# A change to a kernel

A Trainium2 kernel in raw Bass. Each change is traced through the code before it is run; then its result is given, and at the end why.

## The inputs

From the reference program:

~~~python
D_MODEL = 1024
BATCH = 1
SEQ = 128
DEPTH = 2
DEC_BATCH = 1
DEC_SEQ = 256
PAST_LEN = 128
GRID_W = 64
A_WIDTH = D_MODEL // 4
B_WIDTH = D_MODEL // 4
C_WIDTH = D_MODEL // 2
MIX_WIDTH = A_WIDTH + B_WIDTH + C_WIDTH
N_HEADS_ATTN = 8
HEAD_DIM = C_WIDTH // N_HEADS_ATTN
POOL_WINDOWS = (2, 4, 8, 16)
N_POOL_GROUPS = 4
POOL_GROUP_C = B_WIDTH // N_POOL_GROUPS
NA_ROWS_MAX = 8
NA_COLS = 16
NA_QB = NA_COLS
NA_KB = 2 * NA_COLS
PEER_HEADS = 8
PEER_KEYS = 128
PEER_EXPERTS = PEER_KEYS * PEER_KEYS
PEER_TOPK = 16
PEER_QDIM = 256
PEER_HALF = PEER_QDIM // 2
PEER_CHUNK = 128
IN_COLS = 3 * A_WIDTH + B_WIDTH + 3 * C_WIDTH
IN_SPLITS = [A_WIDTH, 2 * A_WIDTH, 3 * A_WIDTH, 3 * A_WIDTH + B_WIDTH,
             3 * A_WIDTH + B_WIDTH + C_WIDTH, 3 * A_WIDTH + B_WIDTH + 2 * C_WIDTH]
N_MOD = 6
EPS = 1e-6
NEG_INF = -1e30
kernel_name = 'hybrid_conv_pool_natten_peer_diffusion_step'
_drawn_inputs = setup_inputs
def setup_inputs(seed: int = 0) -> dict:
    key = jax.random.key(seed)
    ks = jax.random.split(key, 21)
    nrm = jax.random.normal
    f32 = jnp.float32
    D = D_MODEL
    return {
        'x_prompt': nrm(ks[0], (BATCH, SEQ, D), f32),
        'x_sample': nrm(ks[1], (DEC_BATCH, DEC_SEQ, D), f32),
        'c': nrm(ks[2], (DEC_BATCH, D), f32),
        'cache_k': nrm(ks[3], (DEC_BATCH, DEPTH, N_HEADS_ATTN, PAST_LEN, HEAD_DIM), f32),
        'cache_v': nrm(ks[4], (DEC_BATCH, DEPTH, N_HEADS_ATTN, PAST_LEN, HEAD_DIM), f32),
        'c_ctx': nrm(ks[5], (D,), f32),
        'norm1_g': 1.0 + 0.1 * nrm(ks[6], (DEPTH, D), f32),
        'norm2_g': 1.0 + 0.1 * nrm(ks[7], (DEPTH, D), f32),
        'w_ada': nrm(ks[8], (DEPTH, D, N_MOD * D), f32) * (0.5 * D ** -0.5),
        'b_ada': 0.02 * nrm(ks[9], (DEPTH, N_MOD * D), f32),
        'w_in': nrm(ks[10], (DEPTH, D, IN_COLS), f32) * D ** -0.5,
        'conv_w': nrm(ks[11], (DEPTH, 3, A_WIDTH), f32) * 3 ** -0.5,
        'pool_w': nrm(ks[12], (DEPTH, N_POOL_GROUPS, POOL_GROUP_C, POOL_GROUP_C), f32) * POOL_GROUP_C ** -0.5,
        'pool_scale': 1.0 + 0.1 * nrm(ks[13], (DEPTH, B_WIDTH), f32),
        'rpb': 0.1 * nrm(ks[14], (DEPTH, N_HEADS_ATTN, 2 * NA_ROWS_MAX - 1, 2 * NA_COLS - 1), f32),
        'w_out': nrm(ks[15], (DEPTH, MIX_WIDTH, D), f32) * MIX_WIDTH ** -0.5,
        'peer_wq': nrm(ks[16], (DEPTH, D, PEER_HEADS * PEER_QDIM), f32) * D ** -0.5,
        'peer_subkeys': nrm(ks[17], (DEPTH, PEER_HEADS, 2, PEER_KEYS, PEER_HALF), f32) * PEER_HALF ** -0.5,
        'peer_u': nrm(ks[18], (DEPTH, PEER_EXPERTS, D), f32) * D ** -0.5,
        'peer_v': nrm(ks[19], (DEPTH, PEER_EXPERTS, D), f32) * 0.5,
        'final_g': 1.0 + 0.1 * nrm(ks[20], (D,), f32),
    }
def setup_inputs(seed=0):
    import zlib
    import numpy as np
    out = dict(_drawn_inputs(seed))
    spreads = {}
    factors = {'rpb': 7.575}
    for name, (base, spread) in spreads.items():
        noise = np.random.default_rng([zlib.crc32(name.encode()), seed]).standard_normal(out[name].shape)
        drawn = base * np.exp(spread * noise) if base else spread * noise
        out[name] = __import__('jax').numpy.asarray(drawn.astype(out[name].dtype))
    for name, factor in factors.items():
        out[name] = (out[name] * factor).astype(out[name].dtype)
    return out
~~~

## The kernel

This version passes the check below. Parts that the changes do not touch are left out, as marked.

~~~python
from contextlib import ExitStack
import numpy as np
import concourse.bass as bass
from concourse import mybir
F32 = mybir.dt.float32
F32R = mybir.dt.float32r
U32 = mybir.dt.uint32
BF16 = mybir.dt.bfloat16
ALU = mybir.AluOpType
ACT = mybir.ActivationFunctionType
AX = mybir.AxisListType
P = 128
# ... lines 13 to 17 left out
TB = T // P
# ... lines 19 to 34 left out
PH, TOPK, NK = 8, 16, 128
HP = 2 * PH
# ... lines 37 to 39 left out
NEG = -3.0e38
ROW_ADA, ROW_G1, ROW_G2, ROW_PS, ROW_CONV, ROW_FG, NROWS = 0, 48, 56, 64, 66, 72, 80
SH1, SC1, GT1, SH2, SC2, GT2 = (KC * i for i in range(6))
C_ID, C_ONE, C_IOTA, C_TOK, C_RCNT = 0, 128, 256, 384, 392
NCONST = C_RCNT + 2 * T
N_ADA1, N_ADA2, N_IN, N_OUT, N_WQ = 8, 16, 10, 4, 8
N_MOD = 24
MOD_UNIT = 32
W_IN0 = (N_ADA1, 0)
W_ADA2 = (W_IN0[0] + N_IN, None)
W_OUT0 = (W_ADA2[0] + N_ADA2, N_IN)
W_WQ0 = tuple(n + N_OUT for n in W_OUT0)
W_SK0 = tuple(n + N_WQ for n in W_WQ0)
W_PER = tuple(n + 2 for n in W_SK0)
WR = 4
AR = 4
U_PER = NB // 2
V_PER = 2 * NG
SP_OUT0, SP_WQ0 = 2 * N_IN, 2 * (N_IN + N_OUT)
N_SPLIT = SP_WQ0 + 2 * N_WQ
assert all(n % WR == 0 for n in W_PER) and U_PER % WR == 0 and V_PER % WR == 0
FILLS = (W_PER[0] + U_PER + V_PER) // WR
ADA_TURN = 18
OUT_AHEAD = 21
# ... lines 64 to 71 stand in the diff
LATE_OUT = {0: (), 1: (0,), 2: (1,), 3: (2,), 4: (3, 4)}
# ... lines 73 to 78 stand in the diff
    def __init__(self, nc, ctx, name, per, credit=0):
        self.sem = ctx.enter_context(nc.semaphore(name))
        self.per, self.credit = per, credit
    def at(self, l, k):
        return l * self.per + (self.credit + k)
class Chain:
    def __init__(self, eng, sig, base, per):
        self.eng, self.sem, self.base, self.per, self.n = eng, sig.sem, base, per, 0
    def then(self, ins, passed=None):
        self.n += 1
        ins.then_inc(self.sem, 1)
        self.eng.wait_ge(self.sem, self.base + self.n)
        if passed is not None:
            self.eng.sem_inc(passed.sem, 1)
    def close(self):
        assert self.n == self.per, (self.n, self.per)
def build(nc, x_t, c_t, c_rows, vecs_t, w_ada, w_mod, w_in, w_out, w_q, subkeys_t, u_t, v_t, bias_t, pool_t, ck_t, cv_t, consts,
          y_n, k_t, v_n):
    ctx = ExitStack()
    place = [BASE]
    def at(name, shape, dtype=F32, offset=None):
        size = (2 if dtype == BF16 else 4) * int(np.prod(shape[1:]))
        if offset is None:
            offset = place[0]
            place[0] += -(-size // 32) * 32
        assert offset + size <= nc.sbuf_usable_end, (name, offset + size)
        return nc.alloc_sbuf_tensor_at(name, list(shape), dtype, offset=offset)
# ... lines 106 to 115 left out
    mods = (mods_0, at("mods_next", [P, 6 * KC, 2], offset=silu_at))
    gs = (gs_0, at("gs_next", [P, 2, KC, 2], offset=silu_at + 6 * KC * 2 * 4))
# ... lines 118 to 123 left out
    best = at("best", [P, PH, TOPK])
    best_iu = at("best_iu", [P, PH, TOPK], U32)
    part = at("part", [P, 2, PH, TOPK])
    split_end = place[0]
    gate_hi = at("gate_hi", [P, P], F32R, offset=split_end - 4 * (2 * PH * TOPK + 2 * PH * TOPK))
    gate_lo = at("gate_lo", [P, P], offset=split_end - 4 * (PH * TOPK + 2 * PH * TOPK))
# ... lines 130 to 155 left out
    vT = at("vT", [P, 4, T], offset=pr_at)
# ... lines 157 to 163 left out
    hidden_end = place[0]
    s_sb = at("s_sb", [P, HP, NK])
    s_all = at("s_all", [P, TB - 1, HP, NK])
    picked = at("picked", [P, 3, PH * TOPK])
    gsum = at("gsum", [P, 2, PH])
    one_a = at("one_a", [P, 4, P])
    one_b = at("one_b", [P, 4, P])
    top_s = at("top_s", [P, HP, TOPK])
    place[0] -= 4 * HP * TOPK
    two_b = [at("two_b", [P, 4, 2, P], F32R)]
    two_a = [at("two_a", [P, 4, P], F32R)]
    g_all = at("g_all", [P, NK, P])
    pq = at("pq", [P, HP, T], offset=place[0] - 4 * NK * P)
    h_at = BASE + 4 * C_RCNT + 4 * KC * T
    left = at("left", [P, HP, NK], offset=h_at)
    two_b.append(at("two_b_next", [P, 4, 2, P], F32R, offset=h_at))
    two_a.append(at("two_a_next", [P, 4, P], F32R, offset=h_at + 4 * 8 * P))
    pickT = at("pickT", [P, 3, P], offset=h_at + 4 * HP * NK)
    top_i = at("top_i", [P, HP, TOPK], offset=h_at + 4 * HP * NK + 12 * P)
    top_iu = at("top_iu", [P, HP, TOPK], U32, offset=h_at + 4 * HP * NK + 12 * P + 4 * HP * TOPK)
    place[0] = hidden_end
    v_hi = at("v_hi", [P, 4, 512], F32R)
    v_lo = at("v_lo", [P, 4, 512], F32R)
    w_hi = at("w_hi", [P, 2 * G, T], F32R)
    w_lo = at("w_lo", [P, 2 * G, T], F32R)
    w32 = at("w32", [P, 2, T])
    gate2 = at("gate2", [P, 2, G, T])
    act2 = at("act2", [P, 2, G, T], offset=h_at)
    acc = at("acc", [P, TB, D])
    c_b = at("c_b", [P, 2, D])
    mod_w = at("mod_w", [P, 2, 2, D])
    mod_p = at("mod_p", [P, D])
# ... lines 196 to 201 stand in the diff
    gate_dram = nc.dram_tensor("gate_scratch", (NK, P, T), F32).ap()
    row_dram = nc.dram_tensor("row_scratch", (1, 2 * D), F32).ap()
    act_dram = nc.dram_tensor("act_scratch", (NB, P, T), F32).ap()
    gate_cells = gate_dram.rearrange("a b (t o) -> (a b t) o", o=1)
    ident = cst[:, C_ID:C_ID + P]
    ones = cst[:, C_ONE:C_ONE + P]
    iota = cst[:, C_IOTA:C_IOTA + P]
    token = cst[:, C_TOK:C_TOK + 1]
    def S(name, per, credit=0):
        return Signal(nc, ctx, name, per, credit)
    const_ld = S("const_ld", 0)
    x_ld = S("x_ld", 0)
    c_ld = S("c_ld", 0)
    vec_ld = S("vec_ld", 0)
    silu_rdy = S("silu_rdy", 0)
    zero_rdy = S("zero_rdy", 0)
    w_ld = [S(f"w_ld{i}", 16 * FILLS) for i in range(WR)]
    mix_ld = S("mix_ld", 16)
    w_used = S("w_used", W_PER[0])
    sq_rdy = S("sq_rdy", 2 * KC)
    sum_mm = S("sum_mm", 2)
    var_rdy = S("var_rdy", 2)
    std_rdy = S("std_rdy", 2)
# ... lines 225 to 266 left out
    pq_mm = S("pq_mm", HP)
    pq_mul = S("pq_mul", HP, credit=4)
    pq_evac = S("pq_evac", HP, credit=2)
    sc_mm = S("sc_mm", 4 * TB)
    sc_evac = S("sc_evac", 4 * TB)
    route_ch = S("route_ch", ROUTE_STEPS * TB)
    gexp_in = S("gexp_in", TB)
    gexp_rdy = S("gexp_rdy", TB)
    pk_rdy = S("pk_rdy", GT)
    pk_mm = S("pk_mm", GT)
    pk_evac = S("pk_evac", GT)
    NQ = GT * GATE_STEPS
    one_rdy = S("one_rdy", NQ)
    gq_mm = S("gq_mm", NQ, credit=1)
    gq_evac = S("gq_evac", NQ, credit=1)
    ghi_rdy = S("ghi_rdy", GT)
    glw_rdy = S("glw_rdy", GT)
    hot_rdy = S("hot_rdy", NQ)
    two_rdy = S("two_rdy", NQ)
    tq_mm = S("tq_mm", NQ, credit=2)
    half_rdy = S("half_rdy", NQ)
    tq_evac = S("tq_evac", NQ, credit=2)
    g_st = [S(f"g_st{i}", 16 * GT, credit=16) for i in range(PIECES)]
    nought_rdy = S("nought_rdy", 0)
# ... lines 291 to 296 stand in the diff
    h_mm = S("h_mm", NB, credit=2)
    gelu_rdy = S("gelu_rdy", NB, credit=2)
    act_st = [S(f"act_st{i}", 16 * (NB // AR), credit=16) for i in range(AR)]
    ga_ld = [S(f"ga_ld{i}", 32 * (NG // 2)) for i in range(2)]
    w32_rdy = S("w32_rdy", NB)
    whi_rdy = S("whi_rdy", NB)
    wlo_rdy = S("wlo_rdy", NB)
    NV = 2 * NB
    vhi_rdy = S("vhi_rdy", NV)
    vlo_rdy = S("vlo_rdy", NV, credit=4 * G)
    v_mm = S("v_mm", NV, credit=4)
    ac_evac = S("ac_evac", 2)
    ah_evac = S("ah_evac", 1)
    xa_mm = S("xa_mm", KC)
    xa_evac = S("xa_evac", KC, credit=KC)
    y_st = S("y_st", 0)
    gt_st = S("gt_st", 0)
    fin_ld = S("fin_ld", 0)
    xt_mm = S("xt_mm", 0)
    xt_evac = S("xt_evac", 0)
    og_rdy = S("og_rdy", 0)
    xo2_rdy = S("xo2_rdy", 0)
    oq_rdy = S("oq_rdy", 0)
    ov_rdy = S("ov_rdy", 0)
# ... lines 321 to 333 left out
    pool_passed = S("pool_passed", 0)
# ... lines 335 to 382 left out
    def _(sp):
        for sig in g_st:
            sp.sem_inc(sig.sem, sig.credit)
        for sig in act_st:
            sp.sem_inc(sig.sem, sig.credit)
# ... lines 388 to 391 left out
        for l in range(DEPTH):
# ... lines 393 to 409 left out
            def store_gates(tb, piece):
                keys = slice(piece * (NK // PIECES), (piece + 1) * (NK // PIECES))
                sp.dma_start(gate_dram[keys, :, bass.ds(tb * P, P)].rearrange("a b t -> b a t"), g_all[:, keys]) \
                  .then_inc(g_st[piece].sem, 16)
# ... lines 414 to 417 left out
                sp.wait_ge(gelu_rdy.sem, gelu_rdy.at(l, 0) + (i * (2 * WR) + 2 * (s - WR)))
                for b in range(2):
                    p = 2 * ((s + 1) % 2) + b
                    sp.dma_start(act_dram[i * (2 * WR) + (2 * (s - WR - 1) + b)], act_h[:, p]) \
                      .then_inc(act_st[p].sem, 16)
            def more_u(i, gates_of=None, pieces=(), acts=True):
                for s in range(WR):
                    sp.wait_ge(ulo_rdy.sem, ulo_rdy.at(l, 0) + (i * (2 * WR) + 2 * (s + 1 - WR)))
                    load_u(i * WR + s, s)
                    if acts or s:
                        store_acts(i, s)
                    if s < len(pieces):
                        sp.wait_ge(ulo_rdy.sem, ulo_rdy.at(l, 0) + (i * (2 * WR) + 2 * (s + 1 - WR) + 1))
                        store_gates(gates_of, pieces[s])
            more_u(1, acts=False)
            more_u(2)
            def gates_made(tb):
                sp.wait_ge(gq_evac.sem, gq_evac.at(l, (tb - SCATTERED + 1) * GATE_STEPS))
                sp.sem_inc(sp_passed.sem, 1)
                sp.wait_ge(tq_evac.sem, tq_evac.at(l, (tb - SCATTERED + 1) * GATE_STEPS))
                sp.sem_inc(sp_passed.sem, 1)
            for turn in range(3, NB // 8):
                tb = max((b for b in range(SCATTERED, TB) if GATES_END[b] < turn), default=None)
                pieces = GATE_PIECES.get(turn - GATES_END[tb] - 1, ()) if tb is not None else ()
# ... lines 442 to 449 stand in the diff
                    sp.dma_start(dst[:, buf], src[bass.ds(g * G, G)].rearrange("b e t -> e b t")) \
                      .then_inc(ga_ld[buf].sem, 16)
            def load_v(g, half, slot):
                sp.dma_start(wring[:, slot].rearrange("p k n -> p (k n)"), v_t[l, g, half]).then_inc(w_ld[slot].sem, 16)
            for n in range(WR + 1):
                if n < WR:
                    sp.wait_ge(ulo_rdy.sem, ulo_rdy.at(l, NB + 2 * (n + 1 - WR)))
# ... lines 457 to 462 stand in the diff
                        sp.sem_inc(sp_passed.sem, 1)
                    for sig in act_st:
                        sp.wait_ge(sig.sem, sig.at(l, 16 * (4 * G // AR)))
                        sp.sem_inc(sp_passed.sem, 1)
                    sp.wait_ge(sc_st.sem, sc_st.at(l, 16 * PH * TOPK))
                    sp.sem_inc(sp_passed.sem, 1)
                    load_ga(0, 0)
                    sp.wait_ge(g_st[2].sem, g_st[2].at(l, 16 * GT))
                    sp.sem_inc(sp_passed.sem, 1)
                    load_ga(1, 1)
            def group_loads(g, n, ga=True):
                if ga:
                    sp.wait_ge(w32_rdy.sem, l * NB + (g - 1) * G)
                    load_ga(g, n)
                for half in range(2):
                    slot = 2 * n + half
                    sp.wait_ge(vlo_rdy.sem, l * NV + (g * (2 * G) + (G * (half - 3) + vlo_rdy.credit)))
# ... lines 480 to 485 stand in the diff
            for sig in act_st:
                sp.wait_ge(sig.sem, sig.at(l, 16 * (NB // AR)))
                sp.sem_inc(sp_passed.sem, 1)
            with sp.Fori(2, NG // 2) as i:
                for n in range(2):
                    group_loads(i * 2 + n, n)
        for tb in range(TB):
            for half, done, src in ((0, ya_rdy, x_n), (1, yv_rdy, acc)):
                sp.wait_ge(done.sem, tb + 1)
                sp.dma_start(y_n[tb, :, half * 512:(half + 1) * 512], src[:, tb, half * 512:(half + 1) * 512]).then_inc(y_st.sem, 16)
        sp.wait_ge(y_st.sem, 16 * 2 * TB)
    @block.gpsimd
    def _(pool):
        nc.gpsimd.memset(silu_c[:], 0.0).then_inc(zero_rdy.sem, 1)
        def next_modulation():
            for sig in g_st:
                pool.wait_ge(sig.sem, sig.at(0, 16 * GT))
            for sig in act_st:
                pool.wait_ge(sig.sem, sig.at(0, 16 * (2 * G // AR)))
            pool.dma_start(c_b[:].rearrange("p v k -> p (v k)"), c_rows[:, 0:2 * D].to_broadcast([P, 2 * D])) \
                .then_inc(cb_ld.sem, 16)
            def load_mod(n):
                pool.dma_start(mod_w[:, n % 2].rearrange("p r k -> p (r k)"), w_mod[n]).then_inc(mod_ld[n % 2].sem, 16)
# ... lines 509 to 515 left out
            ch.then(nc.gpsimd.tensor_tensor(mods[1][:], mods[1][:],
                                            vec_all[:, 1, 0:6 * KC].unsqueeze(2).to_broadcast([P, 6 * KC, 2]), ALU.add))
            for which, (scale, gain) in enumerate(((SC1, ROW_G1), (SC2, ROW_G2))):
                last = nc.gpsimd.tensor_scalar(gs[1][:, which], mods[1][:, scale:scale + KC], 1.0, None, ALU.add)
            ch.then(last)
            for which, (scale, gain) in enumerate(((SC1, ROW_G1), (SC2, ROW_G2))):
                last = nc.gpsimd.tensor_tensor(gs[1][:, which], gs[1][:, which],
                                               vec_all[:, 1, gain:gain + KC].unsqueeze(2).to_broadcast([P, KC, 2]),
                                               ALU.mult)
            ch.then(last)
            ch.close()
            pool.sem_inc(next_mods_rdy.sem, 1)
        for l in range(DEPTH):
            pool.wait_ge(xa_evac.sem, xa_evac.at(l, 0))
            pool.sem_inc(pool_passed.sem, 1)
            nc.gpsimd.memset(pool_in[:], 0.0).then_inc(pad_rdy.sem, 1)
            nc.gpsimd.memset(norm_t[:, 2, T:TS], 1.0).then_inc(pad_rdy.sem, 1)
            if l == 0:
                pool.wait_ge(w_used.sem, w_used.at(0, N_ADA1))
                pool.sem_inc(pool_passed.sem, 1)
            pool.dma_start(rcnt[:].rearrange("p b t -> p (b t)"), consts[:, C_RCNT:]).then_inc(mix_ld.sem, 16)
            pool.dma_start(pool_blk[:], pool_t[l]).then_inc(poolw_ld.sem, 16)
            pool.dma_start(bias[:].rearrange("p a h k -> p (a h k)"), bias_t[l]).then_inc(bias_ld.sem, 16)
            pool.dma_start(cKT[:].rearrange("p k m -> p (k m)"), ck_t[l]).then_inc(cache_ld.sem, 16)
            pool.dma_start(cV[:], cv_t[l]).then_inc(cache_ld.sem, 16)
            pool.wait_ge(pj_evac.sem, pj_evac.at(l, 16))
            pool.wait_ge(vt_evac.sem, vt_evac.at(l, 4))
            pool.sem_inc(pool_passed.sem, 1)
            pool.dma_start(v_n[l], vN[:, 0]).then_inc(kv_st.sem, 16)
            pool.dma_start(k_t[l], kT[:, :, 0:TCTX]).then_inc(kv_st.sem, 16)
            pool.wait_ge(kv_st.sem, kv_st.at(l, 32))
            pool.sem_inc(pool_passed.sem, 1)
            if l == 0:
                pool.wait_ge(w_used.sem, w_used.at(0, W_ADA2[0] + N_ADA2))
                nc.gpsimd.memset(nought[:], 0.0).then_inc(nought_rdy.sem, 1)
                pool.wait_ge(nought_rdy.sem, 1)
            for piece in range(PIECES):
                keys = slice(piece * (NK // PIECES), (piece + 1) * (NK // PIECES))
                pool.dma_start(gate_dram[keys, :, 0:P].rearrange("a b t -> b a t"),
                               nought[:].unsqueeze(1).to_broadcast([P, NK // PIECES, P])).then_inc(nought_st.sem, 16)
            pool.wait_ge(nought_st.sem, nought_st.at(l, 16 * PIECES))
            pool.sem_inc(pool_passed.sem, 1)
            pool.wait_ge(sc_rdy.sem, sc_rdy.at(l, 1))
            pool.sem_inc(pool_passed.sem, 1)
            for n in range(PH):
# ... lines 561 to 569 stand in the diff
                for v in range(2):
                    pool.dma_start(row_dram[:, v * D:(v + 1) * D].rearrange("a (k p) -> p (a k)", p=P), mods[l][:, GT2:GT2 + KC, v], allow_slow_non_contiguous=True) \
                        .then_inc(gt_st.sem, 16)
                pool.wait_ge(gt_st.sem, 32)
                for sig in g_st:
                    pool.wait_ge(sig.sem, sig.at(l, 16 * GT))
                pool.dma_start(gate_rows[:].rearrange("p v k -> p (v k)"), row_dram.to_broadcast([P, 2 * D])).then_inc(fin_ld.sem, 16)
                pool.dma_start(g_row[:], c_rows[:, 2 * D:3 * D].to_broadcast([P, D])).then_inc(fin_ld.sem, 16)
    @block.tensor
    def _(pe):
        for sig in (gq_mm, tq_mm, h_mm, v_mm):
            pe.sem_inc(sig.sem, sig.credit)
        def sums(N, blocks):
            for k in blocks:
                pe.wait_ge(sq_rdy.sem, N * KC + (k + 1))
                last = nc.tensor.matmul(ps[:, 5, 0:T], ones, h[:, k], start=(k == 0), stop=(k == KC - 1))
                if k == KC - 1:
                    last.then_inc(sum_mm.sem, 1)
        def added_turned(l, k):
            pe.wait_ge(ac_evac.sem, ac_evac.at(l, 1 if k < KC // 2 else 2))
            if k >= KC // 2:
                pe.wait_ge(ah_evac.sem, ah_evac.at(l, 1))
            pe.wait_ge(xa_evac.sem, xa_evac.at(l, k - 1))
            for tb in range(TB):
# ... lines 594 to 602 left out
        for l in range(DEPTH):
# ... lines 604 to 632 left out
            def columns_split(M):
                pe.wait_ge(cl_rdy.sem, cl_rdy.at(l, M + 1))
                if M % 2:
                    pe.sem_inc(w_used.sem, 1)
# ... lines 637 to 749 left out
            def route_scores(tb):
                for n in range(4):
# ... lines 752 to 761 left out
                    if tb == TB - 1 and n % 2:
                        pe.wait_ge(sc_mm.sem, sc_mm.at(l, 4 * tb + n + 1))
                        pe.sem_inc(w_used.sem, 1)
            for tb in range(TB):
                route_scores(tb)
            def hidden_step(jb, s):
                J = l * NB + (jb * 8 + s)
                pe.wait_ge(ulo_rdy.sem, J + 1)
                pe.wait_ge(gelu_rdy.sem, J + 1)
                for k in range(KC):
                    for n, (u, hx) in enumerate(((u_hi, h_lo), (u_hi, h_hi), (u_lo, h_hi))):
                        last = nc.tensor.matmul(ps[:, 6 + s % 2, 0:T], u[:, s % 2, k], hx[:, k, 0:T],
                                                start=(k == 0 and n == 0), stop=(k == KC - 1 and n == 2))
                last.then_inc(h_mm.sem, 1)
            pe.wait_ge(sl_rdy.sem, sl_rdy.at(l, 8))
            pe.sem_inc(pe_passed.sem, 1)
            for tb in range(TB):
                for s in range(LEAD_STEPS[tb] + TOPK_STEPS):
                    hidden_step(TB_AT[tb], s)
# ... lines 781 to 784 left out
                for k in range(3):
                    last = nc.tensor.transpose(ps[:, 2, k * P:(k + 1) * P], picked[:, k], ident)
# ... lines 787 to 804 left out
            def unit_step(i, n, last_units):
# ... lines 806 to 820 left out
                if last_units and l + 1 < DEPTH:
                    for k in {13: (0, 1), 14: (2,)}.get(n, ()):
# ... lines 823 to 828 left out
            pe.sem_inc(pe_passed.sem, 1)
            output_units(pe, unit_step)
    @block.scalar
    def _(act):
        for sig in (pj_evac, vt_evac, exp_rdy, t_evac, o_evac, pq_evac, gq_evac, gelu_rdy):
            act.sem_inc(sig.sem, sig.credit)
        def output_square(half, tb):
            act.wait_ge(xo2_rdy.sem, TB * half + tb + 1)
            nc.scalar.activation(gate2[:, half].rearrange("p g t -> p (g t)")[:, tb * 512:(tb + 1) * 512], acc[:, tb, half * 512:(half + 1) * 512],
                                 ACT.Square, accum_out=fin[:, half, tb:tb + 1]).then_inc(oq_rdy.sem, 1)
# ... lines 839 to 880 left out
        for l in range(DEPTH):
# ... lines 882 to 915 left out
            for m in range(2 * N_IN):
# ... lines 917 to 921 left out
                for i in LATE_OUT.get(m, (m,)):
# ... lines 923 to 927 left out
            for n in range(NU + 2):
# ... lines 929 to 935 left out
                if n < NU:
                    keys = P if unit(n)[1] == 0 else KEYS
                    act.wait_ge(nmax_rdy.sem, nmax_rdy.at(l, n + 1))
                    nc.scalar.activation(pr[:, n % 3, 0:keys], ps[:, s_bank(n), 0:keys], ACT.Exp,
                                         bias=stat[:, n % 3, 1:2], accum_out=stat[:, n % 3, 2:3]) \
# ... lines 941 to 979 left out
            for m in range(HP):
# ... lines 981 to 986 left out
                for i in LATE_OUT.get(m, (m,)):
# ... lines 988 to 990 left out
            def hidden_step(jb, s, split=True, gelu=True):
                J = l * NB + (jb * 8 + s)
                if gelu:
                    p = (s - 1) % AR
                    act.wait_ge(h_mm.sem, J + h_mm.credit)
                    act.wait_ge(act_st[p].sem, act_st[p].at(l, 0) + (jb * (8 // AR) + (s - 1) // AR) * 16)
                    nc.scalar.activation(act_h[:, p], ps[:, 6 + p % 2, 0:T], ACT.Gelu_apprx_tanh) \
                        .then_inc(gelu_rdy.sem, 1)
                if split:
                    slot, b = ((s + 1) // 2) % WR, (s + 1) % 2
                    if b == 0:
                        act.wait_ge(w_ld[slot].sem, (jb + (l * FILLS + W_PER[l] // WR + (s + 1) // 8 + 1)) * 16)
                    act.wait_ge(h_mm.sem, J + h_mm.credit)
                    nc.scalar.copy(u_hi[:, b].rearrange("p k e -> p (k e)"),
                                   wring[:, slot].rearrange("p k n -> p (k n)")[:, b * D:(b + 1) * D]) \
                        .then_inc(uhi_rdy.sem, 1)
# ... lines 1007 to 1017 left out
            for tb in range(TB):
                for s in range(LEAD_STEPS[tb] + TOPK_STEPS):
                    hidden_step(TB_AT[tb], s, gelu=s > 0 or 0 < tb <= SCATTERED)
                    if s == LEAD_STEPS[tb] + EXP_STEP:
                        act.wait_ge(gexp_in.sem, l * TB + tb + 1)
                        nc.scalar.activation(picked[:, 2], picked[:, 2], ACT.Exp).then_inc(gexp_rdy.sem, 1)
# ... lines 1024 to 1029 left out
                for sig in g_st:
                    act.wait_ge(sig.sem, sig.at(l, 0) + (tb - SCATTERED) * 16)
                    act.sem_inc(act_passed.sem, 1)
# ... lines 1033 to 1065 left out
            act.wait_ge(sc_st.sem, sc_st.at(l, 16 * PH * TOPK))
            act.sem_inc(act_passed.sem, 1)
# ... lines 1068 to 1123 left out
    def _(dve):
        for sig in (tq_evac, xo_evac, vlo_rdy, xa_evac, pj_mul, pq_mul):
            dve.sem_inc(sig.sem, sig.credit)
        V = nc.vector
        def inverse_root(N, between=None):
# ... lines 1129 to 1131 left out
            V.tensor_scalar(var, ps[:, 5, 0:T], 1.0 / D, EPS, ALU.mult, ALU.add).then_inc(var_rdy.sem, 1)
# ... lines 1133 to 1136 left out
            ch.then(V.tensor_tensor(t, r, r, ALU.mult))
            ch.then(V.tensor_tensor(t, t, var, ALU.mult))
            ch.then(V.tensor_scalar(t, t, -0.5, 1.5, ALU.mult, ALU.add))
            ch.then(V.tensor_tensor(r, r, t, ALU.mult))
            ch.close()
        def query_factor(l):
            dve.wait_ge(pad_rdy.sem, pad_rdy.at(l, 2))
            V.tensor_scalar(norm_t[:, 3, 0:TS], norm_t[:, 2, 0:TS], SCALE, None, ALU.mult).then_inc(qf_rdy.sem, 1)
        def normalised(l, pair):
            k = 2 * pair
            V.tensor_tensor(h[:, k:k + 2], x[:, k:k + 2], norm_t[:, 2, 0:T].unsqueeze(1).to_broadcast([P, 2, T]), ALU.mult) \
                .then_inc(xn_rdy.sem, 1)
        def gains(l, pair):
            k = 2 * pair + 1
            dve.wait_ge(xn_rdy.sem, xn_rdy.at(l, pair + 1))
            for v in range(2):
                last = V.tensor_scalar(h[:, k, seg_cols(v)], h[:, k, seg_cols(v)], gs[l][:, 1, k, v:v + 1],
                                       mods[l][:, SH2 + k, v:v + 1], ALU.mult, ALU.add)
# ... lines 1155 to 1160 left out
        def scaled_low(l, which, hi, lo, k):
            dve.wait_ge(gh_rdy.sem, gh_rdy.at(l, which * (KC + 1) + k + 2))
            for v in range(2):
                last = V.scalar_tensor_tensor(lo[:, k, seg_cols(v)], x[:, k, seg_cols(v)], gs[l][:, which, k, v:v + 1],
                                              hi[:, k, seg_cols(v)].bitcast(F32), ALU.mult, ALU.subtract)
# ... lines 1166 to 1170 left out
        def add_gated(l, gate_row, bank, k, evac):
            for v in range(2):
                last = V.scalar_tensor_tensor(x[:, k, seg_cols(v)], ps[:, bank, seg_cols(v)],
                                              mods[l][:, gate_row + k, v:v + 1], x[:, k, seg_cols(v)],
                                              ALU.mult, ALU.add)
# ... lines 1176 to 1182 left out
        def gated(half, tb):
            cols = slice(half * 512, (half + 1) * 512)
            V.tensor_tensor(acc[:, tb, cols], ps[:, 3 * half + tb], gate_rows[:, min(tb, 1), cols], ALU.mult).then_inc(og_rdy.sem, 1)
        def residual(half, tb):
            cols = slice(half * 512, (half + 1) * 512)
            dve.wait_ge(og_rdy.sem, TB * half + tb + 1)
            V.tensor_tensor(acc[:, tb, cols], acc[:, tb, cols], x_n[:, tb, cols], ALU.add).then_inc(xo2_rdy.sem, 1)
        def inverse_root_rows():
# ... lines 1191 to 1193 left out
            ch.then(V.tensor_tensor(var, fin[:, 0], fin[:, 1], ALU.add))
            V.tensor_scalar(var, var, 1.0 / D, EPS, ALU.mult, ALU.add).then_inc(ov_rdy.sem, 1)
            dve.wait_ge(os_rdy.sem, 1)
            ch.then(V.reciprocal(r, std))
            ch.then(V.tensor_tensor(t, r, r, ALU.mult))
            ch.then(V.tensor_tensor(t, t, var, ALU.mult))
            ch.then(V.tensor_scalar(t, t, -0.5, 1.5, ALU.mult, ALU.add))
            ch.close()
            V.tensor_tensor(r, r, t, ALU.mult).then_inc(or_rdy.sem, 1)
            dve.wait_ge(or_rdy.sem, 1)
        dve.wait_ge(const_ld.sem, 16)
        for l in range(DEPTH):
            def modulation(which, banks, scale, gain):
                dve.wait_ge(ada_tr.sem, ada_tr.at(l, which + 1))
                ch = Chain(dve, mods_ch, mods_ch.at(l, which), 1)
                for i, bank in enumerate(banks):
                    rows = slice(16 * (which + i), 16 * (which + i + 1))
                    last = V.tensor_tensor(mods[0][:, rows], ps[:, bank].rearrange("p (j v) -> p j v", v=32)[:, :, 0:2],
                                           vec_all[:, 0, rows].unsqueeze(2).to_broadcast([P, 16, 2]), ALU.add)
                ch.then(last)
                ch.close()
                V.scalar_tensor_tensor(gs[0][:, which], mods[0][:, scale:scale + KC], 1.0,
                                       vec_all[:, 0, gain:gain + KC].unsqueeze(2).to_broadcast([P, KC, 2]),
                                       ALU.add, ALU.mult).then_inc(mods_rdy.sem, 1)
# ... lines 1218 to 1222 left out
            def projected(m):
# ... lines 1224 to 1231 left out
                V.tensor_tensor(col_t[:, m % 2, 0:TS], ps[:, pj_bank(m), 0:TS], norm_t[:, 3 if 8 <= m < 12 else 2, 0:TS], ALU.mult) \
# ... lines 1233 to 1245 left out
            else:
# ... lines 1247 to 1254 left out
                V.tensor_tensor(col_t[:, 0, 0:TS], ps[:, pj_bank(0), 0:TS], norm_t[:, 2, 0:TS], ALU.mult) \
# ... lines 1256 to 1260 left out
            ch.then(V.tensor_tensor(conv_u[:], branch[:, 4:6], branch[:, 0:2], ALU.mult))
# ... lines 1262 to 1264 left out
            for b in range(2):
                last = V.tensor_scalar(y[:, b], conv_u[:, b], tap(1, b), None, ALU.mult)
            ch.then(last)
            projected(9)
            for w, to, of in ((0, 1, 0), (2, 0, 1)):
                for b in range(2):
                    for lo, hi in SEGS:
                        n = hi - lo - 1
                        out = y[:, b, lo + to:lo + to + n]
                        last = V.scalar_tensor_tensor(out, conv_u[:, b, lo + of:lo + of + n], tap(w, b), out,
                                                      ALU.mult, ALU.add)
# ... lines 1276 to 1278 left out
            V.tensor_tensor(y[:, 0:2], y[:, 0:2], branch[:, 2:4], ALU.mult)
            dve.wait_ge(pj_evac.sem, pj_evac.at(l, 8))
            ch = Chain(dve, pool_ch, pool_ch.at(l, 0), 6)
            ch.then(V.tensor_tensor(pool_s[:, :, 1:PW], pool_in[:, :, 0:PW - 1], pool_in[:, :, 1:PW], ALU.add))
            projected(12)
            ch.then(V.tensor_tensor(pool_r[:, :, 2:PW - 1], pool_s[:, :, 1:PW - 2], pool_s[:, :, 3:PW], ALU.add))
            projected(13)
            ch.then(V.tensor_tensor(pool_s[:, 1, 4:PW - 3], pool_r[:, 1, 2:PW - 5], pool_r[:, 1, 6:PW - 1], ALU.add))
            ch.then(V.tensor_tensor(pool_r[64:P, 1, 8:PW - 7], pool_s[64:P, 1, 4:PW - 11], pool_s[64:P, 1, 12:PW - 3],
                                    ALU.add))
# ... lines 1289 to 1291 left out
            for v, (lo, hi) in enumerate(SEGS):
                cols = slice(SEG_AT[v], SEG_AT[v] + hi - lo)
                last = V.tensor_tensor(pool_d[:, :, lo:hi], pool_s[:, :, cols], rcnt[:, :, lo:hi], ALU.mult)
# ... lines 1295 to 1304 left out
            for b, bank in enumerate((4, 5)):
                last = V.tensor_scalar(y[:, 2 + b], ps[:, bank, 0:T], vec_all[:, l, ROW_PS + b:ROW_PS + b + 1], None,
                                       ALU.mult)
            last.then_inc(branch_rdy.sem, 1)
            ch = Chain(dve, att_ch, att_ch.at(l, 0), 2 * NU)
            for n in range(NU + 1):
                if n < NU:
# ... lines 1312 to 1315 left out
                    V.tensor_scalar(stat[:, n % 3, 1:2], stat[:, n % 3, 0:1], -1.0, None, ALU.mult) \
# ... lines 1317 to 1327 left out
                if n >= 1:
# ... lines 1329 to 1332 left out
                    V.tensor_scalar(pr[:, m % 3, 0:keys], pr[:, m % 3, 0:keys], stat[:, m % 3, 3:4], None,
                                    ALU.mult).then_inc(pr_rdy.sem, 1)
# ... lines 1335 to 1344 left out
                scaled_low(l, 1, g2_hi, g2_lo, k)
            def queried(m):
                dve.wait_ge(pq_mm.sem, pq_mm.at(l, m + 1))
                dve.wait_ge(pq_evac.sem, pq_evac.at(l, m - 1))
                V.tensor_tensor(col_t[:, m % 2, 0:TS], ps[:, pq_bank(m), 0:TS], norm_t[:, 2, 0:TS], ALU.mult) \
                    .then_inc(pq_mul.sem, 1)
            inverse_root(2 * l + 1, between=lambda: columns_low(l, SP_WQ0 + 2))
            columns_low(l, SP_WQ0 + 3)
            queried(0)
            for m in range(1, HP):
                if 1 < m < HP - 2:
                    columns_low(l, SP_WQ0 + 2 + m)
                queried(m)
                if m in NORM_AT:
                    pair = NORM_AT.index(m)
                    normalised(l, pair)
                    gains(l, pair)
                if m - 1 in NORM_AT:
                    low(1, h, NORM_AT.index(m - 1))
            def hidden_step(jb, s):
                J = l * NB + (jb * 8 + s)
                slot, b = ((s + 1) // 2) % WR, (s + 1) % 2
                dve.wait_ge(uhi_rdy.sem, J + 2)
                V.tensor_tensor(u_lo[:, b].rearrange("p k e -> p (k e)"),
# ... lines 1369 to 1380 stand in the diff
                    V.max(top_s[:, n, 0:8], scored[:, n])
                hidden_step(at_, 0)
                for n in range(HP // 2, HP):
                    last = V.max(top_s[:, n, 0:8], scored[:, n])
                ch.then(last)
                hidden_step(at_, 1)
                for n in range(HP // 2):
                    V.match_replace(left[:, n], top_s[:, n, 0:8], scored[:, n], NEG)
                hidden_step(at_, 2)
                for n in range(HP // 2, HP):
                    last = V.match_replace(left[:, n], top_s[:, n, 0:8], scored[:, n], NEG)
                ch.then(last)
                hidden_step(at_, 3)
                for n in range(HP // 2):
                    V.max_index(top_iu[:, n, 0:8], top_s[:, n, 0:8], scored[:, n])
                hidden_step(at_, 4)
                for n in range(HP // 2, HP):
                    V.max_index(top_iu[:, n, 0:8], top_s[:, n, 0:8], scored[:, n])
                hidden_step(at_, 5)
                for n in range(HP // 2):
                    V.max(top_s[:, n, 8:16], left[:, n])
                hidden_step(at_, 6)
                for n in range(HP // 2, HP):
                    last = V.max(top_s[:, n, 8:16], left[:, n])
# ... lines 1405 to 1414 left out
                cand = scored.rearrange("p (h q) (a b) -> p h (q a) b", q=2, b=TOPK)
                ch.then(V.tensor_tensor(cand, tops[:, :, 0].unsqueeze(3).to_broadcast([P, PH, TOPK, TOPK]),
                                        tops[:, :, 1].unsqueeze(2).to_broadcast([P, PH, TOPK, TOPK]), ALU.add))
# ... lines 1418 to 1421 left out
                for n in range(PH):
# ... lines 1423 to 1425 left out
                for n in range(PH):
# ... lines 1427 to 1429 left out
                for n in range(PH):
                    V.max_index(best_iu[:, n, 0:8], best[:, n, 0:8], cands[:, n])
                hidden_step(at_, 13)
                for n in range(PH):
                    last = V.max(best[:, n, 8:16], lefts[:, n])
                ch.then(last)
                gates = picked[:, 2].rearrange("p (h k) -> p h k", k=TOPK)
                V.tensor_tensor(gates, best[:], best[:, :, 0:1].to_broadcast([P, PH, TOPK]), ALU.subtract) \
                    .then_inc(gexp_in.sem, 1)
                hidden_step(at_, 14)
                for n in range(PH):
# ... lines 1441 to 1445 left out
                ch.then(V.tensor_scalar(part_u[:, 1], best_iu[:], TOPK - 1, None, ALU.bitwise_and))
                ch.then(V.tensor_copy(part[:], part_u))
                left4 = left[:].rearrange("p (h q) (a b) -> p h (q a) b", q=2, b=TOPK)
                keys_i = top_i[:].rearrange("p (h q) k -> p h q k", q=2)
                picks = (cand, left4)
                def same_place(q):
                    return V.tensor_tensor(picks[q].rearrange("p h a b -> p (h a) b"),
                                           part[:, q].rearrange("p h k -> p (h k)").unsqueeze(2)
                                           .to_broadcast([P, PH * TOPK, TOPK]),
                                           iota[:, 0:TOPK].unsqueeze(1).to_broadcast([P, PH * TOPK, TOPK]),
                                           ALU.is_equal)
                def key_there(q):
                    return V.tensor_tensor(picks[q], picks[q],
                                           keys_i[:, :, q].unsqueeze(2).to_broadcast([P, PH, TOPK, TOPK]), ALU.mult)
                ch.then(same_place(0))
                hidden_step(at_, 16)
                ch.then(same_place(1))
                hidden_step(at_, 17)
                key_there(0)
                hidden_step(at_, 18)
                ch.then(key_there(1))
                hidden_step(at_, 19)
                dve.wait_ge(gexp_rdy.sem, B + 1)
                ch.then(V.reduce_sum(gsum[:, 0], gates, AX.X))
                ch.then(V.reciprocal(gsum[:, 1], gsum[:, 0]))
                ch.close()
                V.tensor_tensor(gates, gates, gsum[:, 1].unsqueeze(2).to_broadcast([P, PH, TOPK]), ALU.mult)
                if tb < SCATTERED:
                    sc = Chain(dve, sc_ch, sc_ch.at(l, 0), 4)
                    sc.then(V.reduce_sum(picked[:, 0], picks[0].rearrange("p h a b -> p (h a) b"), AX.X))
                    hidden_step(at_, 20)
                    sc.then(V.reduce_sum(picked[:, 1], picks[1].rearrange("p h a b -> p (h a) b"), AX.X))
                    hidden_step(at_, 21)
                    sc.then(V.scalar_tensor_tensor(picked[:, 0], picked[:, 0], float(NK), picked[:, 1], ALU.mult, ALU.add))
# ... lines 1480 to 1487 stand in the diff
                hidden_step(at_, 20)
                V.reduce_sum(picked[:, 1], picks[1].rearrange("p h a b -> p (h a) b"), AX.X) \
                    .then_inc(pk_rdy.sem, 1)
                hidden_step(at_, 21)
                hidden_step(at_, 22)
                hidden_step(at_, 23)
                B = l * GT + tb - SCATTERED
                dve.wait_ge(pk_evac.sem, B + 1)
                dve.sem_inc(dve_passed.sem, 1)
                dve.wait_ge(ghi_rdy.sem, B + 1)
                V.tensor_tensor(gate_lo[:], pickT[:, 2], gate_hi[:].bitcast(F32), ALU.subtract).then_inc(glw_rdy.sem, 1)
                def one_hots(Q, g):
                    tokens = slice(8 * g + 4, 8 * g + 8)
                    dve.wait_ge(tq_mm.sem, Q + 1)
                    V.tensor_tensor(two_a[g % 2][:], iota.unsqueeze(1).to_broadcast([P, 4, P]),
                                    pickT[:, 1, tokens].unsqueeze(2).to_broadcast([P, 4, P]), ALU.is_equal)
                    V.tensor_tensor(two_b[g % 2][:, :, 1], iota.unsqueeze(1).to_broadcast([P, 4, P]),
                                    pickT[:, 0, tokens].unsqueeze(2).to_broadcast([P, 4, P]), ALU.is_equal)
                    for k in range(2, 4):
                        t = 8 * g + 4 + k
                        last = V.tensor_scalar(two_b[g % 2][:, k, 0], iota, pickT[:, 0, t:t + 1],
                                               gate_hi[:, t:t + 1].bitcast(F32), ALU.is_equal, ALU.mult)
                    last.then_inc(hot_rdy.sem, 1)
                def halves_added(Q, g):
                    to = g_all[:, :, 8 * g + 4:8 * g + 8]
                    dve.wait_ge(half_rdy.sem, Q + 1)
                    V.tensor_tensor(to, two_halves(g)[:, 1], to, ALU.add).then_inc(tq_evac.sem, 1)
                one_hots(B * GATE_STEPS, 0)
                for g in range(GATE_STEPS):
                    Q = B * GATE_STEPS + g
                    dve.wait_ge(gq_mm.sem, Q + 1)
                    V.tensor_tensor(one_a[:], iota.unsqueeze(1).to_broadcast([P, 4, P]),
                                    pickT[:, 1, 8 * g:8 * g + 4].unsqueeze(2).to_broadcast([P, 4, P]), ALU.is_equal)
                    for k in range(4):
                        t = 8 * g + k
                        last = V.tensor_scalar(one_b[:, k], iota, pickT[:, 0, t:t + 1],
                                               pickT[:, 2, t:t + 1], ALU.is_equal, ALU.mult)
# ... lines 1525 to 1540 left out
            def w_mult(B, buf, b, p):
                V.tensor_tensor(w32[:, p], act2[:, buf, b], gate2[:, buf, b], ALU.mult).then_inc(w32_rdy.sem, 1)
# ... lines 1543 to 1559 left out
            dve.sem_inc(dve_passed.sem, 1)
# ... lines 1561 to 1565 left out
            def unit_step(i, n, last_units):
# ... lines 1567 to 1578 left out
                if l == 0:
                    m, even = divmod(i * (4 * G) + n - MOD_UNIT - 1, 2)
                    if not even and 0 <= m < 4 * N_MOD:
# ... lines 1582 to 1584 left out
                        V.tensor_tensor_reduce(mod_p[:], mod_w[:, m // 4 % 2, m // 2 % 2], c_b[:, m % 2], 1.0, 0.0,
                                               ALU.mult, ALU.add, mods[1][:, m // 2, m % 2:m % 2 + 1]) \
# ... lines 1587 to 1604 left out
                if last_units and l + 1 == DEPTH:
# ... lines 1606 to 1614 left out
                    if n == 14:
                        dve.wait_ge(xo2_rdy.sem, TB)
                        for tb in range(TB):
                            V.tensor_tensor(x_n[:, tb, 0:512], acc[:, tb, 0:512], g_row[:, 0:512], ALU.mult) \
                                .then_inc(yf_rdy.sem, 1)
            output_units(dve, unit_step, looped=l > 0)
            if l + 1 == DEPTH:
# ... lines 1622 to 1630 left out
                for tb in range(TB):
                    V.scalar_tensor_tensor(acc[:, tb, 512:1024], acc[:, tb, 512:1024], fin[:, 4, tb:tb + 1], g_row[:, 512:1024],
                                           ALU.mult, ALU.mult).then_inc(yv_rdy.sem, 1)
# ... lines 1634 to 1703 left out
~~~

## The check

Each version is built for the chip and then run in the instruction-level simulator with its race detector on. The run must end, and the outputs must be finite and agree with the reference within bounds. A version can fail by a data race, a semaphore race, a deadlock, NaN or inf, wrong values, a read of memory that it has not written, or a refusal by the build. The simulator fills memory that was never written with NaN and refuses most reads of bytes that still belong to an earlier tile.

## Change 1, to the kernel above

~~~diff
--- before.py
+++ after.py
@@ -64,8 +64,8 @@
 TOPK_STEPS, GATE_STEPS = 24, 16
 SCATTERED = 1
 GT = TB - SCATTERED
-LEAD_STEPS = (0, 0, 0)
-TB_AT = (0, 3, 8)
+LEAD_STEPS = (0, 16, 0)
+TB_AT = (0, 3, 10)
 GATES_AT = tuple(TB_AT[tb] + (LEAD_STEPS[tb] + TOPK_STEPS) // 8 for tb in range(TB))
 GATES_END = tuple(at + GATE_STEPS // 8 for at in GATES_AT)
 EXP_STEP = 16
@@ -73,6 +73,7 @@
 NORM_AT = (6, 8, 10, 12)
 PIECES = 8
 GATE_PIECES = {0: (0, 1, 2), 1: (3, 4, 5), 2: (6, 7)}
+TAIL_PIECES = {2: (3,), 3: (4,)}
 ROUTE_STEPS = 16
 BASE = 16512
 class Signal:
@@ -196,6 +197,9 @@
     gate_rows, g_row = c_b, mod_p
     scat_i = at("scat_i", [P, PH * TOPK], U32, offset=hidden_end)
     scat_g = at("scat_g", [P, PH * TOPK], offset=hidden_end + 4 * PH * TOPK)
+    scat_e = at("scat_e", [P, PH * TOPK], offset=hidden_end + 8 * PH * TOPK)
+    scat_p = at("scat_p", [P, PH * TOPK], offset=hidden_end + 12 * PH * TOPK)
+    scat_t = at("scat_t", [P, 8, PH * TOPK], offset=hidden_end + 16 * PH * TOPK)
     nought = at("nought", [P, P], offset=silu_at + 4 * 8 * KC * 2)
     x_n = mod_w[:].rearrange("p a r k -> p (a r) k")[:, 0:TB]
     ps = ctx.enter_context(nc.psum_tensor([P, 8, 512], F32))
@@ -291,6 +295,7 @@
     nought_st = S("nought_st", 16 * PIECES)
     sc_ch = S("sc_ch", 4)
     sc_rdy = S("sc_rdy", 1)
+    sp_rdy = S("sp_rdy", LEAD_STEPS[1])
     sc_st = S("sc_st", 16 * PH * TOPK)
     uhi_rdy = S("uhi_rdy", NB)
     ulo_rdy = S("ulo_rdy", NB)
@@ -442,8 +447,9 @@
                 if pieces and pieces[0] == 0:
                     gates_made(tb)
                 more_u(turn, tb, pieces)
+            gates_made(TB - 1)
             store_acts(NB // (2 * WR), 0)
-            for piece in (6, 7):
+            for piece in range(3):
                 store_gates(TB - 1, piece)
             def load_ga(g, buf):
                 for dst, src in ((gate2, gate_dram), (act2, act_dram)):
@@ -457,6 +463,8 @@
                     load_v(n // 2, n % 2, n)
                 if n:
                     store_acts(NB // (2 * WR), n)
+                for piece in TAIL_PIECES.get(n, ()):
+                    store_gates(TB - 1, piece)
                 if n == 1:
                     for sig in g_st[:2]:
                         sp.wait_ge(sig.sem, sig.at(l, 16 * GT))
@@ -480,6 +488,8 @@
                     load_v(g, half, slot)
             for n in range(2):
                 group_loads(2 + n, n)
+                for piece in ((5,), (6, 7))[n]:
+                    store_gates(TB - 1, piece)
             for sig in g_st[3:]:
                 sp.wait_ge(sig.sem, sig.at(l, 16 * GT))
                 sp.sem_inc(sp_passed.sem, 1)
@@ -561,9 +571,9 @@
                 for k in range(TOPK):
                     j = n * TOPK + k
                     pool.indirect_dma_start(gate_cells, bass.IndirectOffsetOnAxis(ap=scat_i[:, j:j + 1], axis=0),
-                                            scat_g[:, j:j + 1], None, compute_op=ALU.add).then_inc(sc_st.sem, 16)
-                pool.wait_ge(sc_st.sem, sc_st.at(l, 16 * TOPK * (n + 1)))
-                pool.sem_inc(pool_passed.sem, 1)
+                                            scat_g[:, j:j + 1], None, compute_op=ALU.bypass).then_inc(sc_st.sem, 16)
+            pool.wait_ge(sc_st.sem, sc_st.at(l, 16 * PH * TOPK))
+            pool.sem_inc(pool_passed.sem, 1)
             if l == 0:
                 next_modulation()
             if l + 1 == DEPTH:
@@ -1369,12 +1379,21 @@
                                 wring[:, slot].rearrange("p k n -> p (k n)")[:, b * D:(b + 1) * D],
                                 u_hi[:, b].rearrange("p k e -> p (k e)").bitcast(F32), ALU.subtract) \
                     .then_inc(ulo_rdy.sem, 1)
+            def lead_step(s):
+                dve.wait_ge(sp_rdy.sem, sp_rdy.at(l, s + 1))
+                for j in range(8 * s, 8 * s + 8):
+                    last = V.scalar_tensor_tensor(scat_t[:, j % 8], scat_e[:], scat_e[:, j:j + 1], scat_p[:], ALU.is_equal, ALU.mult,
+                                                  accum_out=scat_g[:, j:j + 1])
+                last.then_inc(sc_rdy.sem if s == LEAD_STEPS[1] - 1 else sp_rdy.sem, 1)
             hidden_step(0, -1)
             for tb in range(TB):
                 B = l * TB + tb
                 ch = Chain(dve, route_ch, B * ROUTE_STEPS, ROUTE_STEPS)
                 at_ = TB_AT[tb] + LEAD_STEPS[tb] // 8
                 scored = s_sb[:] if tb == 0 else s_all[:, tb - 1]
+                for s in range(LEAD_STEPS[tb]):
+                    lead_step(s)
+                    hidden_step(TB_AT[tb], s)
                 dve.wait_ge(sc_evac.sem, sc_evac.at(l, 4 * (tb + 1)))
                 dve.sem_inc(dve_passed.sem, 1)
                 for n in range(HP // 2):
@@ -1480,8 +1499,9 @@
                     hidden_step(at_, 22)
                     sc.then(V.tensor_scalar(picked[:, 1], picked[:, 0], float(T), token, ALU.mult, ALU.add))
                     sc.close()
-                    V.tensor_copy(scat_g[:], picked[:, 2])
-                    V.tensor_copy(scat_i[:], picked[:, 1]).then_inc(sc_rdy.sem, 1)
+                    V.tensor_copy(scat_e[:], picked[:, 0])
+                    V.tensor_copy(scat_p[:], picked[:, 2])
+                    V.tensor_copy(scat_i[:], picked[:, 1]).then_inc(sp_rdy.sem, 1)
                     hidden_step(at_, 23)
                     continue
                 V.reduce_sum(picked[:, 0], picks[0].rearrange("p h a b -> p (h a) b"), AX.X)
~~~

### Trace

1. Hunks in order.
   - `LEAD_STEPS` becomes (0,16,0) and `TB_AT` becomes (0,3,10).
   - `TAIL_PIECES` is new.
   - `scat_e`, `scat_p` and `scat_t` are placed at hidden_end + 1024, 1536 and 2048.
   - `sp_rdy` is new, per = 16.
   - SP: `gates_made(TB - 1)` and pieces 0-2 go after the turns, pieces 3 and 4 into the v prologue, 5 and 6,7 after `group_loads(2)` and `group_loads(3)`.
   - Pool: the scatter becomes bypass, with one wait in place of eight.
   - DVE: `lead_step` is added, 16 leads run before block 1's routing, and the scatter copies change.

2. Schedule. GATES_AT = (3, 3+40//8=8, 10+3=13) and GATES_END = (5,10,15). Block 0 routes in turns 0-2, block 1 leads in 3-4, routes in 5-7 and makes gates in 8-9. Block 2 routes in 10-12 and makes gates in 13-14, leaving turn 15. The blocks abut, as before. On DVE the leads call `hidden_step(3, s)`, J=24..39, then `at_` = 3+16//8 = 5 starts at J=40. PE and ACT run `hidden_step(3, s)` for s=0..39, J=24..63, the same J. ACT at s=39: b=0, slot 20%4=0, fill term 3+40//8+1=9. That equals the term for jb=7, s=7 (7+1+1). The exp comes at s=32, DVE-relative 16, after `gexp_in` before step 14.

3. Do the `sp_rdy` counts close? The copy to `scat_i` gives 1. `lead_step(s)` waits for s+1: s=0 waits 1, s=7 waits 8, s=15 waits 16. Steps 0..14 add 15, so the total is 16 = per, and layer 1 waits from 17. Step 15 raises `sc_rdy`, per 1, once a layer. All raisers are DVE instructions, each separated by a wait. This closes.

4. Is the data for the sum right? `sc` has closed before `scat_e[:] <- picked[:, 0]`, which is key0*128+key1. `scat_p` takes the normalised gates. The third copy carries the increment on the strict-FIFO DVE queue, and `lead_step(0)` waits on it, so the same-engine read-after-write has a semaphore. Column j then gets the sum of p_i where e_i == e_j, so equal experts of one token all carry the same sum. The values stay exact: e < 16384, and cell e*384+t < 6.3M, under 2^24. Junk output uses eight separate slots of `scat_t`, reused only after the previous step's wait. The scalar is [P,1] fp32 and both tensors start at partition 0. An `accum_out` on this form adds only if its default does; the Trainium skill does not say how this builder reduces. The VectorE has such an accumulator output, and no printed line objects.

5. Memory under the new scatter buffers. With `scat_i` and `scat_g` they cover hidden_end+0..6144, inside `s_sb` (8192 bytes), block 0's scores and candidates. The last read of those is the `reduce_sum` of `picks[0]`, completed by the `sc` chain. Blocks 1 and 2 use `s_all`, from 8192. Next over these bytes is `v_hi` (0..8192). ACT waits for `sc_st` at 16*128, which follows the DMAs, `sc_rdy` and so all leads. This closes on `act.wait_ge(sc_st.sem, ...)`.

6. Gate stores of block 1. Turns 11, 12, 13 give GATE_PIECES 0, 1, 2, with `gates_made(1)` at turn 11. Piece 7 goes at turn 13, s=1, after ulo_rdy 104-4+1=101. ACT's block 2 gates wait for these stores near step 104, where ulo_rdy is already about 105. No cycle.

7. Block 2. Could `gates_made(2)` before `store_acts(16, 0)` block the pipe? By then `more_u(15)` has stored acts up to 117. Gelu of unit 122 (step 123) is the first to need act 118. Block 2's gates end with step 119, turn 14, so `tq_evac` fills before anyone needs that store. The exact place of the last `halves_added` is left out; up to three further steps of slack exist.

8. Which bytes do the late pieces hold? From hidden_end: `s_sb` 8192, `s_all` to 24576, `picked` to 26112, `gsum` to 26176, `one_a`/`one_b` to 30272, `two_b`/`two_a` to 36416, and `g_all` 36416..101952, 8192 per piece. The output layout (G=4): `v_lo` to 16384, `w_hi` to 28672, `w_lo` to 40960, `w32` to 44032, `gate2` buf 0 to 50176 and buf 1 to 56320, `acc` to 68608, `c_b` to 76800, `mod_w` to 93184, `mod_p` to 97280.
   - Buf 0 touches pieces 0-1, and `g_st[:2]` is awaited.
   - Buf 1 touches 1-2, and `g_st[2]` is awaited. Pieces 0,1,2 are issued before both waits.
   - Pieces 3..7 end at or begin beyond 60992, under `acc`, `c_b`, `mod_w` and `mod_p`. `next_modulation` waits for every `g_st` before `c_b` and `mod_w`. The layer 1 row loads do too. `acc` is evacuated at the layer's end, after loads that SP issues behind `g_st[3:]`.

9. Can Pool's wait on all `g_st` form a cycle with SP? Pieces 6,7 need `group_loads(3)`: w32_rdy 8 and vlo_rdy 24-8+16, that is 16 low units. DVE's first modulation product is at unit 33, MOD_UNIT+1. It comes later, so there is no cycle. Whether DVE or PE awaits `g_st` at the output phase's start is left out; SP's own staging covers the printed buffers.

10. `act2` at h_at overlays `left`, `pickT` and the second one-hot pair. `gates_made(2)` stands before `load_ga(0, 0)`, and the last `tq_evac` implies their readers are done.

11. Coverage: tail pieces 0-2, 3, 4, 5, 6-7 are each stored once, so every `g_st` gets two stores a layer, meeting 16*GT.

12. Scatter without waits between heads. Before, accumulates needed them, since the Trainium skill's DMA page warns that an accumulate loses a write landing between its read and write. Now writes are plain. Two heads choosing one expert for one token hit one cell in two unordered DMAs: uniformly, about 28*256/16384 = 0.44 pairs per token, so such pairs occur. Both carry the identical sum, so any order leaves the right value, and no single DMA repeats an index since each partition is another token. Is it still a race to the detector? The cells are data-dependent. Even before, 16 scatters per head went out unordered over the same `gate_cells` operand, so that operand as a whole is not compared. Cell-exact comparison would report it. That point remains open.

13. `sc_st` is awaited only at its full total (2048 per layer), so DMAs in flight cannot satisfy it early. Clearing by `nought_st` precedes the scatter, and SP awaits the full count before reading, ACT before writing `v_hi`.

14. Weighing: counts, aliases and the late stores close. The riskiest new access is the unordered duplicate scatter write, harmless in value by `accum_out=scat_g[:, j:j+1]` and closed for readers by `sc_st.at(l, 16 * PH * TOPK)`. The forecast is a pass, with a reported DRAM race as the main alternative.

Verdict before the run: it passes the check (chance of passing: 69 in 100).

### Result

The version failed with a data race.

~~~text
RaceCondition: Single-core race (core 0)
WRITE(gate_scratch) without proper synchronization with prior op WRITE(gate_scratch) that updates sc_st to 32, but this WRITE only waited on sc_st >= 0. Both are SDMA packets (numbered per (queue, engine) ring, over the whole run, in the order their producers registered them): prior is packet #16 on SWDGE queue 0 (qPoolDynamic) engine 13; current is packet #42 on SWDGE queue 0 (qPoolDynamic) engine 13: same ring (engine 13), but no packet from #16 up to (not including) #42 carries DMB or WB, and a bit on the later packet itself orders nothing before it. Remedy: DMB or WB on the earlier packet  [cut]
Prior Instruction I-1320 :  PL DMACopy out=[dt.float32@gate_scratch_set:[[1, 6291456], [1, 1]]] in=[dt.float32@scat_g_127_set+1:[[128, 128], [1, 1]], dt.uint32@scat_i_126_set+1:[[128, 128], [1, 1]], R[Pool_last_index_1318]] queue=qPoolDynamic mode=Copy oob_is_err=True cce_op=AluOpType.bypass single_packet=False ant_dge_precooked=False  update:S[sc_st]+=16
Current Instruction I-1398 :  PL DMACopy out=[dt.float32@gate_scratch_set:[[1, 6291456], [1, 1]]] in=[dt.float32@scat_g_127_set+27:[[128, 128], [1, 1]], dt.uint32@scat_i_126_set+27:[[128, 128], [1, 1]], R[Pool_last_index_1396]] queue=qPoolDynamic mode=Copy oob_is_err=True cce_op=AluOpType.bypass single_packet=False ant_dge_precooked=False  update:S[sc_st]+=16
~~~

## Trying a fix

Step 12's open point decides it: `scat_g` columns 1 and 27 are heads 0 and 1, same ring, #16 and #42; the later write awaited only `sc_st` >= 0. The message is cut after its remedy. Any two heads may collide, so each must await the preceding heads' full count.

~~~diff
--- before.py
+++ after.py
@@ -573,6 +573,6 @@
                     pool.indirect_dma_start(gate_cells, bass.IndirectOffsetOnAxis(ap=scat_i[:, j:j + 1], axis=0),
                                             scat_g[:, j:j + 1], None, compute_op=ALU.bypass).then_inc(sc_st.sem, 16)
-            pool.wait_ge(sc_st.sem, sc_st.at(l, 16 * PH * TOPK))
-            pool.sem_inc(pool_passed.sem, 1)
+                pool.wait_ge(sc_st.sem, sc_st.at(l, 16 * TOPK * (n + 1)))
+                pool.sem_inc(pool_passed.sem, 1)
             if l == 0:
                 next_modulation()
~~~

Each head's sixteen plain writes land before the next head issues; one token's experts within a head are distinct. The final wait still reaches 2048 per layer, and `sc_st` gains no increments. The summed values and new schedule stay. The waits depend only on issued DMAs, so they add no cycle. The first race may have hidden faults in the late gate stores or in how `accum_out` reduces; a pass is likelier. Chance of passing: 72 in 100.

The patched version passed the check.

The pass confirms that order between heads was lacking; the patched version was not run on a chip. The patch cures the race: each head's full count orders the next head's writes. It gives up the overlap of scatters across heads and the change's single wait; the plain writes, the leads and the schedule stay. The sums of `lead_step` are still needed, since an ordered plain write replaces what an earlier head wrote. As colliding writers carry the same sum, the cells end with the same values with the patch or without it: the patch supplies the order that the check asks for and mends no wrong value. The other hunks passed only together with it, so none is proven alone.

## Why change 1 failed

The rule is on the Trainium skill's DMA page: neither queue nor ring orders two writes, and a full completion count does. Before the change, the wait inside the head loop supplied that count. Within a head the patched version still issues its scatters unordered and passes, so the comparison goes by cell, not by operand.

On a chip, the harm appears to be none. `lead_step` sums `scat_p` over equal `scat_e`, so both writers carry the same sum and either order leaves it. SP and ACT also await the full count. Not run on a chip.

The trace in hindsight. Step 12 reached the colliding pair, then set it aside: "so that operand as a whole is not compared". That inference rules out comparison of the whole operand only. The step's own next sentence, "Cell-exact comparison would report it", is the remaining case, and it should have decided the forecast.

The printed kernel showed the pattern. It let 16 scatters of one head, with distinct cells, go unordered, and waited exactly between heads, where cells can repeat. Step 12 credited those waits to the accumulate alone, but the check wants an order between two plain writes to one cell as well. Its own estimate of 0.44 pairs per token, about 56 over 128 tokens, made a collision nearly certain.

Step 14 then let equal values count as safety, though the check reported two unordered writes to one cell that, by the code, carry the same sum. The unresolved `accum_out` of step 4 was no fault: the patched version keeps it and passes. Step 8's "end at or begin beyond 60992" is garbled: pieces 3 to 7 begin at 60992 or later.

To carry over. When waits between indirect scatters are removed, work out which DMAs can name the same cell. Equal values may make the missing order harmless, but they do not create the order that a race detector demands.
